# A change to a kernel

A Trainium2 kernel in raw Bass. Each change is traced through the code before it is run; then its result is given, and at the end why.

## The inputs

From the reference program:

~~~python
D_MODEL = 1024
BATCH = 1
SEQ = 512
DEPTH = 1
HEAD_DIM = 64
A_HEADS = 6
A_PATTERNS = ((128, 1), (512, 4), (2048, 16))
A_BLOCK = 128
B_HEADS = 4
B_KEY_DIM = 128
B_VAL_DIM = 64
B_CHUNK = 64
C_HEADS = 6
C_BLOCK = 256
C_TOPK = 3
C_QCHUNK = 32
N_BUCKETS = 32
MAX_DISTANCE = 2048
D_FF = 2816
CONV_WIDTH = 3
PLE_DIM = 256
EPS = 1e-6
NEG_BIG = -1e30
A_WIDTH = A_HEADS * HEAD_DIM
B_QK_WIDTH = B_HEADS * B_KEY_DIM
B_V_WIDTH = B_HEADS * B_VAL_DIM
C_WIDTH = C_HEADS * HEAD_DIM
MIX_WIDTH = A_WIDTH + B_V_WIDTH + C_WIDTH
IN_SPLIT_SIZES = (A_WIDTH, A_WIDTH, A_WIDTH, B_QK_WIDTH, B_QK_WIDTH, B_V_WIDTH, B_V_WIDTH, C_WIDTH, C_WIDTH, C_WIDTH)
IN_WIDTH = sum(IN_SPLIT_SIZES)
kernel_name = 'hybrid_dilated_hgrn2_moba_convffn'
_drawn_inputs = setup_inputs
def setup_inputs(seed: int = 0) -> dict:
    key = jax.random.key(seed)
    ks = jax.random.split(key, 17)
    f32 = jnp.float32
    def nrm(k, shape, scale):
        return jax.random.normal(k, shape, f32) * scale
    def gain(k, shape):
        return 1.0 + 0.02 * jax.random.normal(k, shape, f32)
    return {
        'x': nrm(ks[0], (BATCH, SEQ, D_MODEL), 1.0),
        'p': nrm(ks[1], (DEPTH, BATCH, SEQ, PLE_DIM), 1.0),
        'rel_bias': nrm(ks[2], (A_HEADS + C_HEADS, N_BUCKETS), 0.5),
        'norm_mix': gain(ks[3], (DEPTH, D_MODEL)),
        'w_in': nrm(ks[4], (DEPTH, D_MODEL, IN_WIDTH), D_MODEL ** -0.5),
        'w_out': nrm(ks[5], (DEPTH, MIX_WIDTH, D_MODEL), MIX_WIDTH ** -0.5),
        'lower_bounds': nrm(ks[6], (DEPTH, B_QK_WIDTH), 0.1),
        'hgrn_gnorm': gain(ks[7], (DEPTH, B_VAL_DIM)),
        'norm_ffn': gain(ks[8], (DEPTH, D_MODEL)),
        'w_up': nrm(ks[9], (DEPTH, D_MODEL, 2 * D_FF), D_MODEL ** -0.5),
        'conv_w': nrm(ks[10], (DEPTH, CONV_WIDTH, 2 * D_FF), CONV_WIDTH ** -0.5),
        'conv_b': nrm(ks[11], (DEPTH, 2 * D_FF), 0.01),
        'w_down': nrm(ks[12], (DEPTH, D_FF, D_MODEL), D_FF ** -0.5),
        'norm_ple': gain(ks[13], (DEPTH, D_MODEL)),
        'w_pe': nrm(ks[14], (DEPTH, PLE_DIM, D_MODEL), PLE_DIM ** -0.5),
        'w_pg': nrm(ks[15], (DEPTH, D_MODEL, D_MODEL), D_MODEL ** -0.5),
        'norm_final': gain(ks[16], (D_MODEL,)),
    }
def setup_inputs(seed=0):
    import zlib
    import numpy as np
    out = dict(_drawn_inputs(seed))
    spreads = {}
    factors = {'norm_mix': 6.067,
     'hgrn_gnorm': 8.0,
     'norm_ffn': 15.294,
     'conv_b': 29.46,
     'norm_ple': 200.0,
     'norm_final': 23.335,
     'w_pg': 22.928,
     'p': 8.0,
     'w_pe': 8.0}
    for name, (base, spread) in spreads.items():
        noise = np.random.default_rng([zlib.crc32(name.encode()), seed]).standard_normal(out[name].shape)
        drawn = base * np.exp(spread * noise) if base else spread * noise
        out[name] = __import__('jax').numpy.asarray(drawn.astype(out[name].dtype))
    for name, factor in factors.items():
        out[name] = (out[name] * factor).astype(out[name].dtype)
    return out
~~~

## The kernel

This version passes the check below. Parts that the changes do not touch are left out, as marked.

~~~python
from contextlib import ExitStack
import numpy as np
import concourse.bass as bass
from concourse import mybir
ALU = mybir.AluOpType
ACT = mybir.ActivationFunctionType
F32 = mybir.dt.float32
F32R = mybir.dt.float32r
I32 = mybir.dt.int32
P = 128
SEQ = 512
D = 1024
KT = D // P
TT = SEQ // P
HEAD = 64
FF = 2816
FT = FF // P
PLE = 256
EPS = 1e-6
# ... lines 20 to 32 left out
UNITS = []
GROUPS = []
def _unit(matrix, k0, nk, c0, nc=P):
    UNITS.append((matrix, k0, nk, c0, nc))
def _group(kind, index):
    GROUPS.append((kind, index, len(UNITS) - 1))
# ... lines 39 to 51 left out
    for _kind, _a, _c in (("q", A_Q, C_Q), ("k", A_K, C_K), ("v", A_V, C_V)):
# ... lines 53 to 55 left out
for _f in range(KT):
# ... lines 57 to 59 left out
for _j in range(FT):
# ... lines 61 to 63 left out
    _group("value", _j)
DOWN = len(UNITS)
for _f in range(KT):
    for _k0 in range(0, FT, KT):
        _unit("w_down", _k0, min(KT, FT - _k0), _f * P)
    _group("x", 2 * KT + _f)
PE_UNITS = len(UNITS)
# ... lines 71 to 84 stand in the diff
PROBS = 5
TURNED = 5
# ... lines 87 to 99 left out
TICK_SLOTS = range(B_OUT_SLOT + 1, B_OUT_SLOT + 1 + TICKS // TT)
# ... lines 101 to 108 left out
    here = sum(k <= values_place(slot) for k in tick_places(slot)) if slot in TICK_SLOTS else 0
    return TT * sum(s < slot for s in TICK_SLOTS) + here
def split_late(slot):
    return TICK_SLOTS[0] < slot < PROJ - 1
# ... lines 113 to 145 left out
def build(nc, a, out):
    bias_dram = nc.dram_tensor("bias_table", [HEADS, TABLE], F32, kind="Internal").ap()
    with ExitStack() as ctx:
        def sb(name, shape, dt=F32, stack=ctx):
            return stack.enter_context(nc.sbuf_tensor(name, shape, dt))
        def sem(name):
            return ctx.enter_context(nc.semaphore(name))
        sb("before_x", [P, 32])
        x_t = sb("x_t", [P, KT, SEQ])
        h_hi = sb("h_hi", [P, KT, SEQ], F32R)
        h_lo = sb("h_lo", [P, KT, SEQ], F32R)
        raw = sb("raw", [P, RAW, 1024])
        w_hi = sb("w_hi", [P, SPLIT, 1024], F32R)
        w_lo = sb("w_lo", [P, SPLIT, 1024], F32R)
        square = sb("square", [P, 4 * P])
        ident, ones, half_ones, flip = (square[:, i * P:(i + 1) * P] for i in range(4))
        sumsq = sb("sumsq", [P, SEQ])
        scratch = sb("scratch", [P, 4, SEQ])
        r_row = sb("r_row", [P, SEQ])
        vec_cols = sb("vec_cols", [P, 4 * KT + 1])
        conv_cols = sb("conv_cols", [P, 4, 2 * FT])
        eps_col = sb("eps_col", [P, 1])
# ... lines 168 to 174 stand in the diff
        k_lo = sb("k_lo", [P, 3, 2, SEQ], F32R, mixing)
        v_tok = sb("v_tok", [P, 3, TT, P], F32, mixing)
        v_t = sumsq
# ... lines 178 to 190 left out
        bias = sb("bias", [P, 2, 2, SEQ], F32, mixing)
# ... lines 192 to 210 left out
        conv_g = sb("conv_g", [P, 3, SEQ])
        conv_v = sb("conv_v", [P, 3, SEQ])
        p_hi = sb("p_hi", [P, 2, SEQ], F32R)
        p_lo = sb("p_lo", [P, 2, SEQ], F32R)
        mlp = ExitStack()
# ... lines 216 to 229 stand in the diff
        ident_in, square_in, masks_in, vec_in, conv_in, table_in = (
            sem(s) for s in ("ident_in", "square_in", "masks_in", "vec_in", "conv_in", "table_in"))
        x_in = [sem(f"x_in{t}") for t in range(TT)]
        filled = sem("filled")
        vec_turned, vec_ready, conv_turned, conv_ready = (
            sem(s) for s in ("vec_turned", "vec_ready", "conv_turned", "conv_ready"))
        x_kept_dve, x_kept_act = sem("x_kept_dve"), sem("x_kept_act")
        table_sum, table_ready, table_out = sem("table_sum"), sem("table_ready"), sem("table_out")
        x_turned, x_ready, sq_ready, sumsq_ready = (sem(s) for s in ("x_turned", "x_ready", "sq_ready", "sumsq_ready"))
# ... lines 239 to 241 left out
        squares_summed, root_chain, root_ready = sem("squares_summed"), sem("root_chain"), sem("root_ready")
# ... lines 243 to 251 left out
        bias_in = [sem("bias_in0"), sem("bias_in1")]
        scored, logits, exped, inverted, normed = (sem(s) for s in ("scored", "logits", "exped", "inverted", "normed"))
        probs_turned, probs_t_ready, weighted = (sem(s) for s in ("probs_turned", "probs_t_ready", "weighted"))
        mix_hi_ready, mix_ready = sem("mix_hi_ready"), sem("mix_ready")
        tap2_ready, tap1_ready, tap0_ready, silu_ready, prod_ready = (
            sem(s) for s in ("tap2_ready", "tap1_ready", "tap0_ready", "silu_ready", "prod_ready"))
# ... lines 258 to 268 stand in the diff
        GROUP_AT = {(g[0], g[1]): i for i, g in enumerate(GROUPS)}
        def wait_taken(eng, group, rnd=0):
            kind, index, _ = GROUPS[group]
            if kind == "x":
# ... lines 273 to 278 stand in the diff
            t = b_f if level == 0 else b_tot
            first = pair * 1024 + (0 if level == 0 else tot_at(level))
            return bass.AP(tensor=t[:, 0, :].tensor, offset=t[:, 0, :].offset + first + to[0], ap=[[2048, P], *to[1]])
        def kq_of(pair, to):
            return bass.AP(tensor=b_kq[:, 0, 0, :].tensor, offset=b_kq[:, 0, 0, :].offset + pair * 1024, ap=[[4096, P], *to])
        ATT_AT = {(b, b): b for b in range(TT)}
# ... lines 285 to 289 left out
        def _(sp):
# ... lines 291 to 314 left out
            with sp.Fori(0, UP_ROUNDS, 1) as rnd:
                for u in range(UP + UP_PEELED, UP + UP_PEELED + UP_ROUND):
                    load_unit(u, rnd)
            for u in range(DOWN, N_UNITS):
                load_unit(u)
# ... lines 320 to 333 stand in the diff
                at = k * nc_cols + c
                hi, lo = w_hi[:, slot, at:at + P], w_lo[:, slot, at:at + P]
                pe.matmul(bank, hi, x_hi, start=first, stop=False)
                pe.matmul(bank, hi, x_lo, start=False, stop=False)
                return pe.matmul(bank, lo, x_hi, start=False, stop=last)
            def wait_h(stage, k):
                pe.wait_ge(h_lo_ready, stage * KT + k + 1)
            def begin_unit(u, group, rnd=0):
                pe.wait_ge(wlo_ready, rnd * UP_ROUND + (u + 1))
                if group >= 2:
                    wait_taken(pe, group - 2, rnd)
            def sum_squares(stage):
                pe.wait_ge(sumsq_ready, KT * stage)
                pe.matmul(turned[0][:, :], ones, sumsq[:, :], start=True, stop=True).then_inc(squares_summed, 1)
# ... lines 348 to 567 left out
            for u in range(DOWN, PE_UNITS):
# ... lines 569 to 574 left out
                for k in range(nk):
                    if f == 0:
                        pe.wait_ge(act_ready, k0 + k + 1)
                    mm = products(acc[group % 2][:, :], u % SPLIT, k, P, 0, act_hi[:, k0 + k, :], act_lo[:, k0 + k, :],
                                  k0 + k == 0, k0 + k == FT - 1)
                mm.then_inc(unit_done, 1)
                if u == DOWN + 8:
                    pe.wait_ge(p_in, 16)
                    for c in range(2):
# ... lines 584 to 641 stand in the diff
            for i, name in enumerate(("norm_mix", "norm_ffn", "norm_ple", "norm_final")):
                src = a[name] if name == "norm_final" else a[name][0]
                act.dma_start(vec_rows[i * KT:(i + 1) * KT, :], src.rearrange("(k p) -> k p", p=P)).then_inc(vec_in, 16)
            act.dma_start(vec_rows[4 * KT:4 * KT + 1, :].rearrange("o (h c) -> o h c", h=2),
                          a["hgrn_gnorm"].rearrange("(o u) c -> o u c", u=1).to_broadcast([1, 2, HEAD])).then_inc(vec_in, 16)
# ... lines 647 to 669 left out
            def root(stage):
                v, guess = scratch[:, 0, :], scratch[:, 1, :]
                act.wait_ge(squares_summed, stage)
                act.activation(v, turned[0][:, :], ACT.Identity, bias=eps_col[:, :], scale=1.0 / D).then_inc(root_chain, 1)
                act.wait_ge(root_chain, 3 * stage - 2)
                act.activation(guess, v, ACT.Ln).then_inc(root_chain, 1)
                act.wait_ge(root_chain, 3 * stage - 1)
                act.activation(guess, guess, ACT.Exp, scale=-0.5).then_inc(root_chain, 1)
            def take(group, rnd=0):
# ... lines 679 to 701 left out
                elif kind in ("gate", "value"):
# ... lines 703 to 705 left out
                    if i >= 3:
                        if kind == "gate":
                            act.wait_ge(prod_ready, rnd * UP_PAIRS + (i - 2))
                        else:
                            act.wait_ge(act_ready, rnd * UP_PAIRS + (i - 2))
                    wait_taken(act, group, rnd)
                    col = bass.ds(rnd * UP_PAIRS + c, 1)
                    act.activation(dst, scratch[:, n % 3, :], ACT.Identity, bias=conv_cols[:, 3, col],
                                   scale=conv_cols[:, 2, col]).then_inc(tap2_ready, 1)
# ... lines 715 to 723 stand in the diff
                    return
                if n == 0:
# ... lines 726 to 728 left out
                own = slice(n * HEAD, (n + 1) * HEAD)
# ... lines 730 to 741 left out
            def spread_chunks(pair):
                act.wait_ge(b_kept, kept_after(2 * MASKED_LEVELS + pair))
                for half in range(2):
                    rows, cols = slice(half * HEAD, (half + 1) * HEAD), slice(half * HEAD, (half + 1) * HEAD)
# ... lines 746 to 748 left out
            def b_square(pair):
                act.wait_ge(b_out, pair + 1)
                act.activation(b_f[:, pair, SEQ:2 * SEQ], outs[pair][:, :], ACT.Square).then_inc(b_squared, 1)
            def b_rstd_of(pair):
                v, r = b_tot[:, pair, 0:SEQ], b_tot[:, pair, SEQ:2 * SEQ]
                act.wait_ge(b_summed, pair + 1)
                act.activation(v, turned[1 - pair][:, :], ACT.Identity, bias=eps_col[:, :], scale=1.0 / HEAD).then_inc(b_var, 1)
                act.wait_ge(b_var, pair + 1)
# ... lines 757 to 772 stand in the diff
                keys = (tile_of(n) + 1) * P
                act.wait_ge(logits, n + 1)
                act.activation(probs[:, n % PROBS, 0:keys], probs[:, n % PROBS, 0:keys], ACT.Exp, scale=-1.0,
                               bias=row_min[:, n:n + 1], accum_out=row_sum[:, n:n + 1]).then_inc(exped, 1)
# ... lines 777 to 835 left out
            def beside_unit(u):
# ... lines 837 to 842 left out
                if u == UP + 1:
                    root(1)
                    act.preload_act_table(ACT.Silu)
# ... lines 846 to 860 stand in the diff
                if kind not in (None, "x"):
# ... lines 862 to 873 left out
                if u == DOWN + 10:
# ... lines 875 to 927 stand in the diff
                _, _, nk, _, ncol = UNITS[u]
                dve.wait_ge(whi_ready, rnd * UP_ROUND + (u + 1))
                dve.tensor_tensor(w_lo[:, u % SPLIT, 0:nk * ncol], raw[:, u % RAW, 0:nk * ncol],
                                  w_hi[:, u % SPLIT, 0:nk * ncol].bitcast(F32), ALU.subtract).then_inc(wlo_ready, 1)
# ... lines 932 to 939 left out
                def link(ins):
                    n[0] += 1
                    ins.then_inc(newton, 1)
                    dve.wait_ge(newton, n[0])
# ... lines 944 to 961 left out
            def root_step(stage):
                v, guess = scratch[:, 0, :], scratch[:, 1, :]
                dve.wait_ge(root_chain, 3 * stage)
                dve.tensor_tensor(v, v, guess, ALU.mult).then_inc(root_ready, 1)
                dve.wait_ge(root_ready, 3 * stage - 2)
                dve.tensor_tensor(v, v, guess, ALU.mult).then_inc(root_ready, 1)
                dve.wait_ge(root_ready, 3 * stage - 1)
                dve.scalar_tensor_tensor(out=r_row[:, :], in0=v, scalar=-3.0, in1=guess, op0=ALU.add, op1=ALU.mult)\
                   .then_inc(root_ready, 1)
                dve.wait_ge(root_ready, 3 * stage)
            def times_r(out, bank):
                return dve.tensor_tensor(out, bank, r_row[:, :], ALU.mult)
            def take(group, rnd=0):
# ... lines 975 to 998 left out
                elif kind == "k":
                    if i:
                        dve.wait_ge(k_ready, 4 * i)
                    times_r(scratch[:, 1, :], bank[:, :]).then_inc(acc_taken, 1)
                elif kind == "x":
                    dve.tensor_tensor(x_t[:, i % KT, :], bank[:, :], x_t[:, i % KT, :], ALU.add).then_inc(x_ready, 1)
                elif kind in ("gate", "value"):
                    n = 2 * i + (kind == "value")
# ... lines 1007 to 1016 stand in the diff
                    lo_x(i // KT, i % KT)
                elif kind == "z":
                    z, log1p = scratch[:, i % 2, :], scratch[:, 2 + i % 2, :]
                    part = slice((i % 2) * SEQ, (i % 2 + 1) * SEQ)
# ... lines 1021 to 1040 left out
            def split_piece(slot, hh):
                kind, i, _ = GROUPS[GROUP_OF[slot - 1]]
                own, other = (slice(h * HEAD, (h + 1) * HEAD) for h in (hh, 1 - hh))
                if kind == "q" and 0 <= hh < 2:
                    dve.wait_ge(q_hi_ready, 2 * i + hh + 1)
                    dve.tensor_tensor(q_both[other, i % 3, hh, :], scratch[own, 0, :],
                                      q_both[own, i % 3, hh, :].bitcast(F32), ALU.subtract).then_inc(q_ready, 1)
                elif kind == "k" and 0 <= hh < 2:
                    dve.wait_ge(k_hi_ready, 2 * i + hh + 1)
# ... lines 1050 to 1068 stand in the diff
                dve.wait_ge(prod_ready, count)
                dve.tensor_copy(hi, value).then_inc(act_hi_ready, 1)
                dve.wait_ge(act_hi_ready, count)
                dve.tensor_tensor(lo, value, hi.bitcast(F32), ALU.subtract).then_inc(act_ready, 1)
            def decayed(n):
                level, pair = n // 2, n % 2
                dve.wait_ge(b_scored, n - 1)
                if level == 1:
                    dve.wait_ge(f_ready, B_HEADS)
                    ins = dve.tensor_tensor(b_q[:, pair, :], b_q[:, pair, :], b_f[:, pair, :], ALU.mult)
# ... lines 1079 to 1218 left out
            def beside_unit(u):
# ... lines 1220 to 1223 left out
                if u == UP + 1:
                    root_step(1)
                if u - 1 in GROUP_OF:
                    take(GROUP_OF[u - 1])
# ... lines 1228 to 1234 stand in the diff
                if u == 4:
                    finish_table()
                if UP + 2 < u <= DOWN + 1 and (u - UP) % 2 == 1:
                    split_act((u - UP) // 2 - 1)
                if u <= PROJ and not beside:
                    mixers(u)
                if u == DOWN + 10:
# ... lines 1242 to 1255 stand in the diff
                for u in range(UP + UP_PEELED, UP + UP_PEELED + UP_ROUND):
                    take(GROUP_OF[u - 1], rnd)
                    split_lo(u + 2, rnd)
# ... lines 1259 to 1318 stand in the diff
            pool.wait_ge(filled, 1)
            for hh in range(2):
                other = slice((1 - hh) * HEAD, (2 - hh) * HEAD)
# ... lines 1322 to 1375 left out
~~~

## The check

Each version is built for the chip and then run in the instruction-level simulator with its race detector on. The run must end, and the outputs must be finite and agree with the reference within bounds. A version can fail by a data race, a semaphore race, a deadlock, NaN or inf, wrong values, a read of memory that it has not written, or a refusal by the build. The simulator fills memory that was never written with NaN and refuses most reads of bytes that still belong to an earlier tile.

## Change 1, to the kernel above

~~~diff
--- before.py
+++ after.py
@@ -71,14 +71,16 @@
 for _c in range(2):
     _unit("w_pe", 0, PLE // P, _c * 512, 512)
 PG = len(UNITS)
-for _f in range(KT):
-    _unit("w_pg", 0, KT, _f * P)
-    _group("ple", _f)
+for _c in range(2):
+    for _k0 in range(0, KT, 2):
+        _unit("w_pg", _k0, 2, _c * 512, 512)
 N_UNITS = len(UNITS)
 UP_PEELED, UP_ROUND = 8, 6
 UP_PAIRS = UP_ROUND // 2
 UP_ROUNDS = (2 * FT - UP_PEELED) // UP_ROUND
 assert UP_PEELED + UP_ROUNDS * UP_ROUND == 2 * FT
+OWN_PG = 5
+PIECES = 2 * SEQ // P
 RAW = 3
 SPLIT = 3
 TURN_LAG, VALUE_LAG = 4, 5
@@ -168,7 +170,9 @@
         stat = sb("stat", [P, 4, TT])
         stat_bits = sb("stat_bits", [P, 2, TT], I32)
         parts = sb("parts", [P, TT, KT])
-        sb("after_small", [P, 40])
+        r_tok = sb("r_tok", [P, TT])
+        last_parts = sb("last_parts", [P, TT, 3])
+        sb("after_small", [P, 40 - 4 * TT])
         mixing = ExitStack()
         q_both = sb("q_both", [P, 3, 2, SEQ], F32R, mixing)
         k_both = sb("k_both", [P, 3, 2, SEQ], F32R, mixing)
@@ -216,14 +220,15 @@
         act_hi = sb("act_hi", [P, FT, SEQ], F32R, mlp)
         act_lo = sb("act_lo", [P, FT, SEQ], F32R, mlp)
         mlp.close()
-        pe_out = sb("pe_out", [P, KT, SEQ])
+        pe_out = sb("pe_out", [P, TT, D])
         y_rows = sb("y_rows", [P, TT, D])
-        gain_row = sb("gain_row", [P, D])
+        pg_hi = sb("pg_hi", [P, OWN_PG, 1024], F32R)
+        pg_lo = sb("pg_lo", [P, OWN_PG, 1024], F32R)
+        gain_row = conv_v[:, 0:2, :].rearrange("p a n -> p (a n)")
         p_rows = conv_g[:, 0:2, :].rearrange("p a n -> p (a n)").rearrange("p (t c) -> p t c", t=TT)
         banks = [ctx.enter_context(nc.psum_tensor(f"bank{i}", [P, 512], F32)) for i in range(8)]
         acc, score, turned, outs = banks[0:2], banks[2:4], banks[4:6], banks[6:8]
         PE_BANK = (2, 3, 6, 7)
-        HALF_BANKS = ((banks[3], banks[7]), (banks[4], banks[5]))
         raw_full = [sem(f"raw_full{i}") for i in range(RAW)]
         whi_ready, wlo_ready, unit_done = sem("whi_ready"), sem("wlo_ready"), sem("unit_done")
         acc_taken = sem("acc_taken")
@@ -258,11 +263,12 @@
         act_hi_ready, act_ready = sem("act_hi_ready"), sem("act_ready")
         p_in, p_turned, p_hi_ready, p_ready = (sem(s) for s in ("p_in", "p_turned", "p_hi_ready", "p_ready"))
         pe_done, pe_kept, sig_ready, gated = sem("pe_done"), sem("pe_kept"), sem("sig_ready"), sem("gated")
-        gain_in, y_turned, y_kept, y_squared = (sem(s) for s in ("gain_in", "y_turned", "y_kept", "y_squared"))
-        half_done, half_taken, half_sig, half_gated, half_x, half_turned, half_kept = (
-            sem(s) for s in ("half_done", "half_taken", "half_sig", "half_gated", "half_x", "half_turned", "half_kept"))
-        mean_sum, mean_ready, y_ln, y_guess, y_rstd = (
-            sem(s) for s in ("mean_sum", "mean_ready", "y_ln", "y_guess", "y_rstd"))
+        rows_turned, rows_dve, rows_act = sem("rows_turned"), sem("rows_dve"), sem("rows_act")
+        tok_var, tok_ln, tok_guess, tok_newton = (sem(s) for s in ("tok_var", "tok_ln", "tok_guess", "tok_newton"))
+        pg_done, gain_in, y_added, y_squared, y_gained = (
+            sem(s) for s in ("pg_done", "gain_in", "y_added", "y_squared", "y_gained"))
+        mean_sum, mean_ready, y_ln, y_guess, y_rstd, y_root = (
+            sem(s) for s in ("mean_sum", "mean_ready", "y_ln", "y_guess", "y_rstd", "y_root"))
         y_dve, y_act, stored = (sem(s) for s in ("y_dve", "y_act", "stored"))
         block = ctx.enter_context(nc.Block())
         GROUP_OF = {g[2]: i for i, g in enumerate(GROUPS)}
@@ -273,6 +279,10 @@
                 eng.wait_ge(x_ready, index - KT + 1)
             else:
                 eng.wait_ge(acc_taken, rnd * UP_ROUND + sum(g[0] != "x" for g in GROUPS[:group + 1]))
+        def pg_tiles(w):
+            if w < OWN_PG:
+                return pg_hi[:, w, :], pg_lo[:, w, :]
+            return w_hi[:, (PG + w) % SPLIT, :], w_lo[:, (PG + w) % SPLIT, :]
         def tot_at(level):
             return 1024 - (2048 >> level)
         def tot_of(level, pair, to):
@@ -320,14 +330,18 @@
                 if u == DOWN + RAW:
                     sp.wait_ge(prod_ready, FT)
                     sp.dma_start(p_rows, a["p"][0, 0].rearrange("(t p) c -> p t c", p=P)).then_inc(p_in, 16)
-                if u == PG + RAW:
-                    sp.wait_ge(unit_done, PE_UNITS)
-                    sp.dma_start(gain_row[:, :], a["norm_final"].rearrange("(o d) -> o d", o=1).to_broadcast([P, D]))\
+                    sp.wait_ge(act_ready, FT)
+                    sp.dma_start(gain_row, a["norm_final"].rearrange("(o d) -> o d", o=1).to_broadcast([P, D]))\
                       .then_inc(gain_in, 16)
-            for t, done, count in ((0, y_dve, 1), (1, y_act, 1), (2, y_dve, 2), (3, y_act, 2)):
-                sp.wait_ge(done, count)
+            for t in range(TT - 1):
+                sp.wait_ge(y_act, t + 1)
+                sp.wait_ge(y_dve, t + 1)
                 sp.dma_start(out[0, t * P:(t + 1) * P, :], y_rows[:, t, :]).then_inc(stored, 16)
-            sp.wait_ge(stored, 16 * TT)
+            t = TT - 1
+            for done, cols in ((y_act, slice(0, 512)), (y_dve, slice(512, D))):
+                sp.wait_ge(done, TT)
+                sp.dma_start(out[0, t * P:(t + 1) * P, cols], y_rows[:, t, cols]).then_inc(stored, 16)
+            sp.wait_ge(stored, 16 * (TT + 1))
         @block.tensor
         def _(pe):
             def products(bank, slot, k, nc_cols, c, x_hi, x_lo, first, last):
@@ -584,58 +598,59 @@
                         for t in range(TT):
                             mm = pe.transpose(turned[c][:, t * P:(t + 1) * P], p_rows[:, t, c * P:(c + 1) * P], ident)
                     mm.then_inc(p_turned, 1)
-            for u in range(PE_UNITS, PG):
-                pe.wait_ge(wlo_ready, u + 1)
-                if u == PE_UNITS:
-                    pe.wait_ge(p_ready, 2)
-                for c in range(4):
-                    f = 4 * (u - PE_UNITS) + c
-                    if f >= 4:
-                        pe.wait_ge(pe_kept, f - 3)
-                    for k in range(2):
-                        mm = products(banks[PE_BANK[f % 4]][:, :], u % SPLIT, k, 512, c * P, p_hi[:, k, :], p_lo[:, k, :], k == 0, k == 1)
-                    mm.then_inc(unit_done if c == 3 else pe_done, 1)
-                if u == PE_UNITS:
-                    sum_squares(2)
-            def turn_result(f):
-                pe.wait_ge(x_ready, 2 * KT + f + 1)
-                if f >= 3:
-                    pe.wait_ge(y_squared, TT * (f - 2))
+            def token_products(bank, x_hi, x_lo, m_hi, m_lo, first, last):
+                pe.matmul(bank, x_hi, m_hi, start=first, stop=False)
+                pe.matmul(bank, x_hi, m_lo, start=False, stop=False)
+                return pe.matmul(bank, x_lo, m_hi, start=False, stop=last)
+            def turn_rows(f):
+                pe.wait_ge(x_ready, KT + f + 1)
+                if f >= 2:
+                    pe.wait_ge(rows_act if f % 2 else rows_dve, f // 2)
                 for t in range(TT):
-                    mm = pe.transpose(banks[(2, 3, 6)[f % 3]][:, t * P:(t + 1) * P], x_t[:, f, t * P:(t + 1) * P], ident)
-                mm.then_inc(y_turned, 1)
-            for f in range(KT - 1):
-                u, group = PG + f, GROUP_AT["ple", f]
-                begin_unit(u, group)
-                for k in range(KT):
-                    if f == 0:
-                        wait_h(2, k)
-                    if f and k == 6:
-                        turn_result(f - 1)
-                    mm = products(acc[group % 2][:, :], u % SPLIT, k, P, 0, h_hi[:, k, :], h_lo[:, k, :], k == 0, k == KT - 1)
-                mm.then_inc(unit_done, 1)
-            def turn_half(h):
-                pe.wait_ge(half_x, h + 1)
-                for bank in HALF_BANKS[h]:
-                    for t in (2 * h, 2 * h + 1):
-                        mm = pe.transpose(bank[:, t * P:(t + 1) * P], x_t[:, KT - 1, t * P:(t + 1) * P], ident)
-                    mm.then_inc(half_turned, 1)
-            u, group = N_UNITS - 1, GROUP_AT["ple", KT - 1]
-            begin_unit(u, group)
-            for h in range(2):
-                half = slice(h * SEQ // 2, (h + 1) * SEQ // 2)
-                if h:
-                    wait_taken(pe, group - 1)
-                for k in range(KT):
-                    mm = products(acc[(group + h) % 2][:, half], u % SPLIT, k, P, 0, h_hi[:, k, half], h_lo[:, k, half],
-                                  k == 0, k == KT - 1)
-                    if h and k == 2:
-                        turn_result(KT - 2)
-                    if h and k == 6:
-                        pe.wait_ge(y_squared, TT * (KT - 3))
-                        turn_half(0)
-                mm.then_inc(half_done, 1)
-            turn_half(1)
+                    mm = pe.transpose(turned[f % 2][:, t * P:(t + 1) * P], x_t[:, f, t * P:(t + 1) * P], ident)
+                mm.then_inc(rows_turned, 1)
+            def sum_tokens():
+                pe.wait_ge(sumsq_ready, KT * 2)
+                for t in range(TT):
+                    mm = pe.matmul(banks[0][:, t:t + 1], sumsq[:, t * P:(t + 1) * P], ones[:, 0:1], start=True, stop=True)
+                mm.then_inc(squares_summed, 1)
+            pe.wait_ge(p_ready, 2)
+            for n in range(PIECES):
+                c, t = n // TT, n % TT
+                u = PE_UNITS + c
+                if t == 0:
+                    pe.wait_ge(wlo_ready, u + 1)
+                if c:
+                    pe.wait_ge(pe_kept, n - 3)
+                tokens = slice(t * P, (t + 1) * P)
+                for k in range(2):
+                    cols = slice(k * 512, (k + 1) * 512)
+                    mm = token_products(banks[PE_BANK[t]][:, :], p_hi[:, k, tokens], p_lo[:, k, tokens],
+                                        w_hi[:, u % SPLIT, cols], w_lo[:, u % SPLIT, cols], k == 0, k == 1)
+                mm.then_inc(unit_done if t == TT - 1 else pe_done, 1)
+                if n == 4:
+                    sum_tokens()
+                turn_rows(n)
+            pe.wait_ge(tok_var, 1)
+            for g in range(PIECES):
+                c, t = g // TT, g % TT
+                tokens = slice(t * P, (t + 1) * P)
+                if g in (2, 3):
+                    pe.wait_ge(pe_kept, g + 3)
+                if g >= TT:
+                    pe.wait_ge(sig_ready, g - TT + 1)
+                for cols in (slice(0, 512),) if g < PIECES - 1 else (slice(0, 256), slice(256, 512)):
+                    for k in range(KT):
+                        w = 4 * c + k // 2
+                        if t == 0 and k % 2 == 0:
+                            pe.wait_ge(wlo_ready, PG + w + 1)
+                        if g == 0:
+                            wait_h(2, k)
+                        hi, lo = pg_tiles(w)
+                        at = slice(k % 2 * 512 + cols.start, k % 2 * 512 + cols.stop)
+                        mm = token_products(banks[t][:, cols], h_hi[:, k, tokens], h_lo[:, k, tokens], hi[:, at], lo[:, at],
+                                            k == 0, k == KT - 1)
+                    mm.then_inc(pg_done, 1)
         @block.scalar
         def _(act):
             act.preload_act_table_set("natural_log_exp_and_others")
@@ -715,9 +730,6 @@
                     if kind == "value":
                         act.wait_ge(tap0_ready, rnd * UP_ROUND + n)
                         act.activation(conv_g[:, i % 3, :], conv_g[:, i % 3, :], ACT.Silu).then_inc(silu_ready, 1)
-                elif kind == "ple":
-                    wait_taken(act, group)
-                    act.activation(conv_g[:, i % 3, :], conv_g[:, i % 3, :], ACT.Sigmoid).then_inc(sig_ready, 1)
             def split_piece(slot, n):
                 kind, i, _ = GROUPS[GROUP_OF[slot - 1]]
                 if kind not in ("q", "k") or n >= 2:
@@ -757,16 +769,6 @@
                 act.activation(r, v, ACT.Ln).then_inc(b_ln, 1)
                 act.wait_ge(b_ln, pair + 1)
                 act.activation(r, r, ACT.Exp, scale=-0.5).then_inc(b_rstd, 1)
-            def square_block(f, bank, tiles):
-                if f:
-                    act.wait_ge(y_squared, TT * f)
-                for t in tiles:
-                    cols = slice(t * P, (t + 1) * P)
-                    act.activation(scratch[:, 2, cols], bank[:, cols], ACT.Square, accum_out=parts[:, t, f:f + 1])\
-                       .then_inc(y_squared, 1)
-            def square_result(f):
-                act.wait_ge(y_kept, f + 1)
-                square_block(f, banks[(2, 3, 6)[f % 3]], range(TT))
             def load_bias(pair):
                 act.dma_start(bias[:, pair % 2, :, :], bias_of(pair)).then_inc(bias_in[pair % 2], 16)
             def step_exp(n):
@@ -846,15 +848,12 @@
                 if u == PROJ - 1:
                     for n in range(2):
                         split_piece(u, n)
-                if u + 2 < N_UNITS:
+                if u + 2 < PG:
                     split_hi(u + 2)
                 if u == PE_UNITS:
                     act.preload_act_table_set("natural_log_exp_and_others")
                 if u == 1:
                     spread()
-                if u == PE_UNITS + 1:
-                    root(2)
-                    act.preload_act_table(ACT.Sigmoid)
                 if 2 <= u < 2 + B_HEADS:
                     key_of(u - 2)
                     forget_of(u - 2)
@@ -875,53 +874,85 @@
                     act.wait_ge(p_turned, 1)
                     for c in range(2):
                         act.activation(p_hi[:, c, :], turned[c][:, :], ACT.Copy).then_inc(p_hi_ready, 1)
-                if PE_UNITS <= u < PG:
-                    for c in range(4):
-                        f = 4 * (u - PE_UNITS) + c
-                        if c < 3:
-                            act.wait_ge(pe_done, 3 * (u - PE_UNITS) + c + 1)
-                        else:
-                            act.wait_ge(unit_done, u + 1)
-                        act.activation(pe_out[:, f, :], banks[PE_BANK[f % 4]][:, :], ACT.Copy).then_inc(pe_kept, 1)
-                if PG + 1 < u < N_UNITS - 1:
-                    square_result(u - 2 - PG)
             for u in range(UP + UP_PEELED):
                 beside_unit(u)
             with act.Fori(0, UP_ROUNDS, 1) as rnd:
                 for u in range(UP + UP_PEELED, UP + UP_PEELED + UP_ROUND):
                     split_hi(u + 2, rnd)
                     take(GROUP_OF[u - 1], rnd)
-            for u in range(DOWN, N_UNITS):
+            for u in range(DOWN, PE_UNITS + 1):
                 beside_unit(u)
-            def sigmoid_half(h):
-                half = conv_g[:, (KT - 1) % 3, h * SEQ // 2:(h + 1) * SEQ // 2]
-                act.wait_ge(half_taken, h + 1)
-                act.activation(half, half, ACT.Sigmoid).then_inc(half_sig, 1)
-            def square_half(h):
-                act.wait_ge(half_turned, 2 * h + 2)
-                square_block(KT - 1, HALF_BANKS[h][1], (2 * h, 2 * h + 1))
-            def guess_half(h):
-                v, guess = stat[:, 1, 2 * h:2 * h + 2], stat[:, 2, 2 * h:2 * h + 2]
-                act.wait_ge(mean_ready, h + 1)
-                act.activation(guess, v, ACT.Ln).then_inc(y_ln, 1)
-                act.wait_ge(y_ln, h + 1)
-                act.activation(guess, guess, ACT.Exp, scale=-0.5).then_inc(y_guess, 1)
-            def scale_half(h):
-                t = 2 * h + 1
-                act.wait_ge(half_kept, h + 1)
-                act.wait_ge(y_rstd, 3 * (h + 1))
-                act.activation(y_rows[:, t, :], y_rows[:, t, :], ACT.Copy, scale=stat[:, 0, t:t + 1]).then_inc(y_act, 1)
-            sigmoid_half(0)
-            square_result(KT - 3)
-            square_result(KT - 2)
-            square_half(0)
-            sigmoid_half(1)
+            def keep_pe(n):
+                if n % TT < TT - 1:
+                    act.wait_ge(pe_done, n - n // TT + 1)
+                else:
+                    act.wait_ge(unit_done, PE_UNITS + n // TT + 1)
+                act.activation(pe_out[:, n % TT, n // TT * 512:(n // TT + 1) * 512], banks[PE_BANK[n % TT]][:, :], ACT.Copy)\
+                   .then_inc(pe_kept, 1)
+            def split_pg(w):
+                u = PG + w
+                act.wait_ge(raw_full[u % RAW], 16 * (u // RAW + 1))
+                act.wait_ge(unit_done, PE_UNITS if w < OWN_PG else PG)
+                act.activation(pg_tiles(w)[0], raw[:, u % RAW, :], ACT.Copy).then_inc(whi_ready, 1)
+            def keep_rows(f):
+                act.wait_ge(rows_turned, f + 1)
+                act.activation(y_rows[:, :, f * P:(f + 1) * P], turned[f % 2][:, :].rearrange("p (t c) -> p t c", t=TT), ACT.Copy)\
+                   .then_inc(rows_act, 1)
+            def root_of_tokens():
+                v, guess = stat[:, 1, :], stat[:, 2, :]
+                act.wait_ge(squares_summed, 2)
+                act.activation(v, banks[0][:, 0:TT], ACT.Identity, bias=eps_col[:, :], scale=1.0 / D).then_inc(tok_var, 1)
+                act.wait_ge(tok_var, 1)
+                act.activation(guess, v, ACT.Ln).then_inc(tok_ln, 1)
+                act.wait_ge(tok_ln, 1)
+                act.activation(guess, guess, ACT.Exp, scale=-0.5).then_inc(tok_guess, 1)
+            def sigmoid_of(g, n, cols):
+                act.wait_ge(pg_done, n + 1)
+                if g >= 3:
+                    act.wait_ge(y_added, g - 2)
+                act.activation(conv_g[:, g % 3, cols], banks[g % TT][:, cols], ACT.Sigmoid, scale=r_tok[:, g % TT:g % TT + 1])\
+                   .then_inc(sig_ready, 1)
+            def square_of(g, n, cols):
+                c, t = g // TT, g % TT
+                act.wait_ge(y_added, n + 1)
+                if n:
+                    act.wait_ge(y_squared, n)
+                act.activation(scratch[:, 2, cols], y_rows[:, t, c * 512 + cols.start:c * 512 + cols.stop], ACT.Square,
+                               accum_out=last_parts[:, t, c + n - g:c + n - g + 1]).then_inc(y_squared, 1)
+            def scale_rows(t, root, count):
+                act.wait_ge(root, count)
+                act.wait_ge(y_gained, t + 1)
+                act.activation(y_rows[:, t, 0:512], y_rows[:, t, 0:512], ACT.Copy, scale=stat[:, 0, t:t + 1]).then_inc(y_act, 1)
+            whole, left, right = slice(0, 512), slice(0, 256), slice(256, 512)
+            for n in range(PIECES):
+                keep_pe(n)
+                if n == 5:
+                    root_of_tokens()
+                if n % 2:
+                    keep_rows(n)
+                else:
+                    split_pg(n // 2)
+            act.preload_act_table(ACT.Sigmoid)
+            act.wait_ge(tok_newton, 3)
+            for g in range(PIECES - 1):
+                sigmoid_of(g, g, whole)
+                if g < TT:
+                    split_pg(4 + g)
+                square_of(g, g, whole)
+            scale_rows(0, y_root, 1)
+            scale_rows(1, y_root, 1)
+            sigmoid_of(PIECES - 1, PIECES - 1, left)
+            scale_rows(2, y_root, 2)
+            square_of(PIECES - 1, PIECES - 1, left)
+            sigmoid_of(PIECES - 1, PIECES, right)
             act.preload_act_table_set("natural_log_exp_and_others")
-            guess_half(0)
-            scale_half(0)
-            square_half(1)
-            guess_half(1)
-            scale_half(1)
+            square_of(PIECES - 1, PIECES, right)
+            t = TT - 1
+            act.wait_ge(mean_ready, 1)
+            act.activation(stat[:, 2, t:t + 1], stat[:, 1, t:t + 1], ACT.Ln).then_inc(y_ln, 1)
+            act.wait_ge(y_ln, 1)
+            act.activation(stat[:, 2, t:t + 1], stat[:, 2, t:t + 1], ACT.Exp, scale=-0.5).then_inc(y_guess, 1)
+            scale_rows(t, y_root, 3)
         @block.vector
         def _(dve):
             def split_lo(u, rnd=0):
@@ -1007,10 +1038,6 @@
                     if n >= 3:
                         dve.wait_ge(tap0_ready, rnd * UP_ROUND + (n - 2))
                     times_r(scratch[:, n % 3, :], bank[:, :]).then_inc(acc_taken, 1)
-                elif kind == "ple":
-                    if i >= 3:
-                        dve.wait_ge(x_ready, 2 * KT + i - 2)
-                    times_r(conv_g[:, i % 3, :], bank[:, :]).then_inc(acc_taken, 1)
             def use(group, rnd=0):
                 kind, i, unit = GROUPS[group]
                 if kind == "x":
@@ -1050,19 +1077,6 @@
                     dve.tensor_copy(k_both[other, i % 3, hh, :], k_both[own, i % 3, hh, :].bitcast(F32)).then_inc(k_ready, 1)
                     dve.tensor_tensor(k_lo[own, i % 3, hh, :], scratch[own, 1, :], k_both[own, i % 3, hh, :].bitcast(F32),
                                       ALU.subtract).then_inc(k_ready, 1)
-            def add_gated(f):
-                dve.wait_ge(sig_ready, f + 1)
-                dve.wait_ge(pe_kept, f + 1)
-                g = conv_g[:, f % 3, :]
-                dve.tensor_tensor(g, g, pe_out[:, f, :], ALU.mult).then_inc(gated, 1)
-                dve.wait_ge(gated, f + 1)
-                dve.tensor_tensor(x_t[:, f, :], x_t[:, f, :], g, ALU.add).then_inc(x_ready, 1)
-            def keep_result(f):
-                dve.wait_ge(y_turned, f + 1)
-                cols = slice(f * P, (f + 1) * P)
-                dve.tensor_tensor(y_rows[:, :, cols], banks[(2, 3, 6)[f % 3]][:, :].rearrange("p (t c) -> p t c", t=TT),
-                                  gain_row[:, cols].rearrange("p (o c) -> p o c", o=1).to_broadcast([P, TT, P]), ALU.mult)\
-                   .then_inc(y_kept, 1)
             def split_act(j, rnd=0):
                 count, value = rnd * UP_PAIRS + (j + 1), conv_v[:, j % 3, :]
                 hi, lo = (t[:, bass.ds(rnd * UP_PAIRS + j, 1), :].rearrange("p o n -> p (o n)") for t in (act_hi, act_lo))
@@ -1228,7 +1242,7 @@
                 if u == PROJ - 1:
                     for hh in range(2):
                         split_piece(u, hh)
-                if u + 2 < N_UNITS and not split_late(u):
+                if u + 2 < PG and not split_late(u):
                     split_lo(u + 2)
                 if kind:
                     use(GROUP_OF[u - 1])
@@ -1242,14 +1256,6 @@
                     for c in range(2):
                         dve.wait_ge(p_hi_ready, c + 1)
                         dve.tensor_tensor(p_lo[:, c, :], turned[c][:, :], p_hi[:, c, :].bitcast(F32), ALU.subtract).then_inc(p_ready, 1)
-                if u == PE_UNITS + 1:
-                    root_step(2)
-                if u > PG:
-                    add_gated(u - 1 - PG)
-                    if u > PG + 1:
-                        if u == PG + 2:
-                            dve.wait_ge(gain_in, 16)
-                        keep_result(u - 2 - PG)
             for u in range(UP + UP_PEELED):
                 beside_unit(u)
             with dve.Fori(0, UP_ROUNDS, 1) as rnd:
@@ -1259,60 +1265,100 @@
                     use(GROUP_OF[u - 1], rnd)
                     if (u - UP) % 2 == 1:
                         split_act((u - UP) // 2 - 1, rnd)
-            for u in range(DOWN, N_UNITS):
+            for u in range(DOWN, PE_UNITS + 1):
                 beside_unit(u)
-            def take_half(h):
-                half, f = slice(h * SEQ // 2, (h + 1) * SEQ // 2), KT - 1
-                dve.wait_ge(half_done, h + 1)
-                dve.tensor_tensor(conv_g[:, f % 3, half], acc[(GROUP_AT["ple", f] + h) % 2][:, half], r_row[:, half],
-                                  ALU.mult).then_inc(half_taken, 1)
-            def gate_half(h):
-                half, f = slice(h * SEQ // 2, (h + 1) * SEQ // 2), KT - 1
-                g = conv_g[:, f % 3, half]
-                dve.wait_ge(half_sig, h + 1)
-                dve.tensor_tensor(g, g, pe_out[:, f, half], ALU.mult).then_inc(half_gated, 1)
-                dve.wait_ge(half_gated, h + 1)
-                dve.tensor_tensor(x_t[:, f, half], x_t[:, f, half], g, ALU.add).then_inc(half_x, 1)
-            def keep_half(h):
-                tiles, cols = slice(2 * h, 2 * h + 2), slice((KT - 1) * P, KT * P)
-                dve.wait_ge(half_turned, 2 * h + 1)
-                dve.tensor_tensor(y_rows[:, tiles, cols],
-                                  HALF_BANKS[h][0][:, h * SEQ // 2:(h + 1) * SEQ // 2].rearrange("p (t c) -> p t c", t=2),
-                                  gain_row[:, cols].rearrange("p (o c) -> p o c", o=1).to_broadcast([P, 2, P]), ALU.mult)\
-                   .then_inc(half_kept, 1)
-            def mean_half(h):
-                tiles = slice(2 * h, 2 * h + 2)
-                dve.wait_ge(y_squared, TT * (KT - 1) + 2 * (h + 1))
-                dve.tensor_reduce(out=stat[:, 0, tiles], in_=parts[:, tiles, :], axis=mybir.AxisListType.X, op=ALU.add)\
-                   .then_inc(mean_sum, 1)
-                dve.wait_ge(mean_sum, h + 1)
-                dve.tensor_scalar(stat[:, 1, tiles], stat[:, 0, tiles], 1.0 / D, EPS, ALU.mult, ALU.add).then_inc(mean_ready, 1)
-            def root_half(h):
-                y, v, guess, t = (stat[:, n, 2 * h:2 * h + 2] for n in range(4))
-                dve.wait_ge(y_guess, h + 1)
-                dve.tensor_tensor(t, v, guess, ALU.mult).then_inc(y_rstd, 1)
-                dve.wait_ge(y_rstd, 3 * h + 1)
-                dve.scalar_tensor_tensor(out=t, in0=t, scalar=-0.5, in1=guess, op0=ALU.mult, op1=ALU.mult).then_inc(y_rstd, 1)
-                dve.wait_ge(y_rstd, 3 * h + 2)
-                dve.scalar_tensor_tensor(out=y, in0=t, scalar=1.5, in1=guess, op0=ALU.add, op1=ALU.mult).then_inc(y_rstd, 1)
-            def scale_half(h):
-                dve.wait_ge(half_kept, h + 1)
-                dve.wait_ge(y_rstd, 3 * (h + 1))
-                dve.tensor_scalar(y_rows[:, 2 * h, :], y_rows[:, 2 * h, :], stat[:, 0, 2 * h:2 * h + 1], None, ALU.mult)\
-                   .then_inc(y_dve, 1)
-            take_half(0)
-            keep_result(KT - 2)
-            gate_half(0)
-            keep_half(0)
-            take_half(1)
-            mean_half(0)
-            gate_half(1)
-            root_half(0)
-            scale_half(0)
-            keep_half(1)
-            mean_half(1)
-            root_half(1)
-            scale_half(1)
+            def split_pg(w):
+                hi, lo = pg_tiles(w)
+                dve.wait_ge(whi_ready, PG + w + 1)
+                dve.tensor_tensor(lo, raw[:, (PG + w) % RAW, :], hi.bitcast(F32), ALU.subtract).then_inc(wlo_ready, 1)
+            def keep_rows(f):
+                dve.wait_ge(rows_turned, f + 1)
+                dve.tensor_copy(y_rows[:, :, f * P:(f + 1) * P], turned[f % 2][:, :].rearrange("p (t c) -> p t c", t=TT))\
+                   .then_inc(rows_dve, 1)
+            def root_of_tokens():
+                v, guess, t = (stat[:, n, :] for n in (1, 2, 3))
+                dve.wait_ge(tok_guess, 1)
+                dve.tensor_tensor(t, v, guess, ALU.mult).then_inc(tok_newton, 1)
+                dve.wait_ge(tok_newton, 1)
+                dve.tensor_tensor(t, t, guess, ALU.mult).then_inc(tok_newton, 1)
+                dve.wait_ge(tok_newton, 2)
+                dve.scalar_tensor_tensor(out=r_tok[:, :], in0=t, scalar=-3.0, in1=guess, op0=ALU.add, op1=ALU.mult)\
+                   .then_inc(tok_newton, 1)
+            def add_gated(g, n, cols):
+                c, t = g // TT, g % TT
+                here = slice(c * 512 + cols.start, c * 512 + cols.stop)
+                dve.wait_ge(sig_ready, n + 1)
+                dve.wait_ge(pe_kept, g + 1)
+                if g == 0:
+                    dve.wait_ge(rows_act, KT // 2)
+                    dve.wait_ge(rows_dve, KT // 2)
+                dve.tensor_tensor(conv_g[:, g % 3, cols], conv_g[:, g % 3, cols], pe_out[:, t, here], ALU.mult).then_inc(gated, 1)
+                dve.wait_ge(gated, n + 1)
+                dve.tensor_tensor(y_rows[:, t, here], y_rows[:, t, here], conv_g[:, g % 3, cols], ALU.add).then_inc(y_added, 1)
+            def gain_rows(t):
+                dve.wait_ge(y_squared, t + 1)
+                dve.tensor_tensor(y_rows[:, t, 0:512], y_rows[:, t, 0:512], gain_row[:, 0:512], ALU.mult).then_inc(y_gained, 1)
+            root_links = [0]
+            def root_of(t0, t1):
+                y, v, guess, t = (stat[:, n, t0:t1] for n in range(4))
+                bits = stat_bits[:, :, t0:t1]
+                def link(ins):
+                    root_links[0] += 1
+                    ins.then_inc(y_rstd, 1)
+                    dve.wait_ge(y_rstd, root_links[0])
+                dve.wait_ge(y_squared, TT + t1)
+                link(dve.tensor_tensor(v, last_parts[:, t0:t1, 0], last_parts[:, t0:t1, 1], ALU.add))
+                link(dve.tensor_scalar(v, v, 1.0 / D, EPS, ALU.mult, ALU.add))
+                link(dve.tensor_scalar(bits[:, 0, :], v.bitcast(I32), 1, None, ALU.logical_shift_right))
+                link(dve.tensor_scalar(bits[:, 1, :], bits[:, 0, :], -1.0, float(0x5F3759DF), ALU.mult, ALU.add))
+                first = bits[:, 1, :].bitcast(F32)
+                for step in range(3):
+                    y0 = first if step == 0 else guess
+                    link(dve.tensor_tensor(t, v, y0, ALU.mult))
+                    link(dve.scalar_tensor_tensor(out=t, in0=t, scalar=-0.5, in1=y0, op0=ALU.mult, op1=ALU.mult))
+                    if step < 2:
+                        link(dve.scalar_tensor_tensor(out=guess, in0=t, scalar=1.5, in1=y0, op0=ALU.add, op1=ALU.mult))
+                    else:
+                        dve.scalar_tensor_tensor(out=y, in0=t, scalar=1.5, in1=y0, op0=ALU.add, op1=ALU.mult).then_inc(y_root, 1)
+            def finish_rows(t, root, count):
+                dve.wait_ge(root, count)
+                dve.scalar_tensor_tensor(out=y_rows[:, t, 512:D], in0=y_rows[:, t, 512:D], scalar=stat[:, 0, t:t + 1],
+                                         in1=gain_row[:, 512:D], op0=ALU.mult, op1=ALU.mult).then_inc(y_dve, 1)
+            whole, left, right = slice(0, 512), slice(0, 256), slice(256, 512)
+            for n in range(0, PIECES, 2):
+                keep_rows(n)
+                split_pg(n // 2)
+            root_of_tokens()
+            for g in range(PIECES - 1):
+                add_gated(g, g, whole)
+                if g < TT:
+                    split_pg(4 + g)
+                if g == 1:
+                    dve.wait_ge(gain_in, 16)
+                if 1 <= g <= TT:
+                    gain_rows(g - 1)
+                if g == 5:
+                    root_of(0, 2)
+                    finish_rows(0, y_root, 1)
+                    finish_rows(1, y_root, 1)
+            root_of(2, 3)
+            add_gated(PIECES - 1, PIECES - 1, left)
+            add_gated(PIECES - 1, PIECES, right)
+            finish_rows(2, y_root, 2)
+            t = TT - 1
+            y, v, guess, turn = (stat[:, n, t:t + 1] for n in range(4))
+            dve.wait_ge(y_squared, PIECES + 1)
+            dve.tensor_reduce(out=stat[:, 3, t:t + 1], in_=last_parts[:, t:t + 1, :], axis=mybir.AxisListType.X, op=ALU.add)\
+               .then_inc(mean_sum, 1)
+            dve.wait_ge(mean_sum, 1)
+            dve.tensor_scalar(v, stat[:, 3, t:t + 1], 1.0 / D, EPS, ALU.mult, ALU.add).then_inc(mean_ready, 1)
+            dve.wait_ge(y_guess, 1)
+            dve.tensor_tensor(turn, v, guess, ALU.mult).then_inc(tok_newton, 1)
+            dve.wait_ge(tok_newton, 4)
+            dve.scalar_tensor_tensor(out=turn, in0=turn, scalar=-0.5, in1=guess, op0=ALU.mult, op1=ALU.mult).then_inc(tok_newton, 1)
+            dve.wait_ge(tok_newton, 5)
+            dve.scalar_tensor_tensor(out=y, in0=turn, scalar=1.5, in1=guess, op0=ALU.add, op1=ALU.mult).then_inc(y_root, 1)
+            finish_rows(t, y_root, 3)
         @block.gpsimd
         def _(pool):
             pool.memset(eps_col[:, :], EPS).then_inc(filled, 1)
~~~

### Trace

1. Hunks in order.
 - Units: `w_pg` becomes 8 units of 2 k-tiles × 512 columns, and the "ple" groups go. `OWN_PG = 5`, `PIECES = 8`.
 - SBUF: `r_tok`, `last_parts`, a smaller pad, `pe_out` as [P,4,1024], `pg_hi/pg_lo`, and `gain_row` as a view of `conv_v`. `HALF_BANKS` is removed.
 - Semaphores: the half_* set is replaced by `rows_*`, `tok_*`, `pg_done`, `y_added`, `y_gained` and `y_root`.
 - SP: the gain DMA moves earlier and the stores are regrouped into 5.
 - PE: token-major PE and PG products, `turn_rows` into banks 4/5, `sum_tokens` into bank 0, PG into banks 0..3.
 - ACT and DVE: unit loops end at `PE_UNITS`, followed by new tails.

2. Space. `act_hi` and `act_lo` hold 2 × 45056 = 90112 B per partition. The overlay is `pe_out` 16384 + `y_rows` 16384 + `pg_hi` 20480 + `pg_lo` 20480 = 73728 B, so it fits. `r_tok` 16 + `last_parts` 48 + pad 96 = 160 B, equal to the old pad of 40 floats.

3. Can overlay writes hit `act_hi`/`act_lo` while PE reads them? `split_pg` on ACT waits `unit_done, PE_UNITS if w < OWN_PG`, after the last down matmul. `keep_pe(0)` waits `pe_done` 1 and `keep_rows(0)` waits `rows_turned` 1, both on later PE instructions; MATMULs complete in order. DVE writes `pg_lo` after `whi_ready`, which follows ACT's wait. Closed.

4. `gain_row` over `conv_v`. At u = DOWN+3, SP has issued `load_unit(u)` before it waits `act_ready, FT`. DVE produces that count at DOWN+1, after `split_lo(DOWN+3)`, whose load is already issued. No cycle, and the last reader of `conv_v` is `split_act`. DVE waits `gain_in` 16 before `gain_rows(0)`. Closed.

5. Unit counts. The last old split is `split_hi/lo(PG-1)`, because `u + 2 < PG` fails at u = PE_UNITS. `split_pg(0)` follows with `whi_ready` PG+1. For w = 5, 6, 7 the `w_hi` slots last held units PG-1, PG-3 and PG-2; the wait `unit_done, PG` covers all three. PE units give PE_UNITS+1 at piece 3 and PG at piece 7. `keep_pe` asks `pe_done` 1, 2, 3, then unit_done, then 4, 5, 6, then unit_done. These agree.

6. PE pieces. Piece 0 uses bank 2 and unit PE_UNITS. Piece 4 reuses bank 2 after `pe_kept` 1, and piece 7 reuses bank 7 after `pe_kept` 4. Weight columns `k*512` match nc = 512. The output is tokens × columns, matching `pe_out[:, t, c*512...]`.

7. `turn_rows(f)`: `x_ready` KT+f+1 fits `index - KT + 1` for index 2*KT+f. `turned` held p data, released by `p_ready` 2. f = 2 waits `rows_dve` 1, f = 3 waits `rows_act` 1, and f = 7 waits `rows_act` 3; ACT copies the odd f and DVE the even f. ACT reads bank 5 while DVE reads bank 4, so they stay apart.

8. `sum_tokens` at n = 4 waits `sumsq_ready` 16, then writes four columns of bank 0 with start=True. The PSUM page says that this clears bits, not data, so all four columns survive. `squares_summed` reaches 2 and ACT reads it. PE waits `tok_var` 1 before g = 0 rewrites bank 0. `r_tok = (v*g*g - 3)*g` has the same form as `r_row`, so the convention is kept. ACT waits `tok_newton` 3 before it uses `r_tok`. Closed.

9. Deadlock over the tails. DVE `split_pg(0)` needs ACT `split_pg(0)`, whose own waits ask for unit PE_UNITS-1 done and its load, behind `keep_pe(0)`, which waits `pe_done` 1. PE g = 0 needs `wlo_ready` up to PG+4, reached after DVE `keep_rows(6)`. g = 4 needs weights 4..7, split beside g = 0..3: ACT issues `split_pg(4+g)` before `square_of(g)`, and DVE issues its part after `add_gated(g)`. At g = 5 `root_of(0, 2)` waits `y_squared` 6, met by ACT's square 5. ACT's `scale_rows(0, y_root, 1)` comes after square 6; DVE has issued the root before `add_gated(6)`. No cycle.

10. Tail values. `last_parts` index c+n-g is 0 or 1 for g < 7; g = 7 gives 1 (n = 7) and 2 (n = 8), and the three-element reduce for t = 3 uses all of them. Tiles 0..2 use columns 0 and 1. The gain is applied to columns 0:512 after the square, and to columns 512:1024 in `finish_rows`. `y_root` reaches 1, 2, 3, all from DVE. SP waits for both halves of each tile, and the total 16*5 matches 5 stores.

11. PG banks: g = 2, 3 wait `pe_kept` 5, 6, the last reads of banks 2 and 3. g = 4..7 wait `sig_ready` 1..4, which releases banks 0..3. `conv_g` slot g%3 waits `y_added` g-2. Whole pieces are safe: ACT reads bank t only after `pg_done` for the piece, and PE's next piece is in another bank.

12. The last piece, g = 7, t = 3. PE runs cols 0:256 into `banks[3]`, increments `pg_done` to 8, then goes directly to cols 256:512 of `banks[3]` and increments to 9. Does PE wait between the two halves? Its only waits at g = 7 are `if g >= TT: pe.wait_ge(sig_ready, g - TT + 1)` (sig_ready 4), before the column loop; t is not 0, so nothing is waited inside it.
 ACT `sigmoid_of(7, 7, left)` waits `pg_done` 8 and `y_added` 5, then reads `banks[3][:, 0:256]`. Neither wait covers the right half; that is `pg_done` 9, asked only by the second sigmoid.
 So a ScalarE read and TensorE writes in bank 3 on all four quadrants are unordered. The right half is 8 × 3 = 24 matmuls of 256 columns, a wide window for the read.

13. Do disjoint columns excuse it? The Trainium skill's PSUM page says no: two engines in one bank and quadrant collide even at disjoint columns, with an error raised and reads returning wrong data. The removed version put its two halves in different banks, `acc[(group + h) % 2]`, and gave DVE and ACT separate `HALF_BANKS`; the new split drops that separation. ACT's earlier `scale_rows(0)` and `scale_rows(1)` may delay the read, but nothing orders it after the right half.

14. Weighing. Addresses, counts and values close elsewhere. The single fault is the bank-3 overlap at g = 7: PE writes columns 256:512 while ACT may read 0:256. The forecast is a PSUM bank conflict reported as a data race. The doubt is whether the detector judges by bank or by bytes; by bytes alone, this version would pass.

Verdict before the run: it fails with a data race (chance of passing: 30 in 100).

### Result

The version failed with a data race.

~~~text
PsumBankConflict: PSUM bank conflict (core 0): Activation READ(bank3) and the earlier PE WRITE(bank3) both use PSUM bank 3, partitions 0-31, and nothing orders them: the earlier instruction is PE instruction #3511 and engine Activation is only synchronized with PE instructions through #3487.
Prior Instruction I-3639 :  PE Matmult out=[dt.float32@bank3_set+256:[[512, 128], [1, 256]]] in=[dt.float32r@w_hi_set+1792:[[3072, 128], [1, 256]], dt.float32r@h_lo_set+3968:[[4096, 128], [1, 128]]] start_tensor_calc=False stop_tensor_calc=True tile_size=(128, 128) tile_position=(0, 0)  update:S[pg_done]++1
Current Instruction I-4636 : ACT Activation wait:S[y_added]>=5 out=[dt.float32@conv_g_set+512:[[1536, 128], [1, 256]]] in=[dt.float32@bank3_set:[[512, 128], [1, 256]], 0, dt.float32@r_tok_set+3:[[4, 128], [1, 1]], 0] func=ActivationFunctionType.Sigmoid  update:S[sig_ready]++1
~~~

## Trying a fix

Steps 12 and 13 found this. PE #3511 is the last write at bank3+256; Activation, known through #3487, lacks exactly the 24 right-half matmuls while reading from column 0. The right half needs another bank: banks[7] is free once `pe_kept` reaches 8.

~~~diff
--- before.py
+++ after.py
@@ -638,4 +638,6 @@
                 if g in (2, 3):
                     pe.wait_ge(pe_kept, g + 3)
+                if g == PIECES - 1:
+                    pe.wait_ge(pe_kept, PIECES)
                 if g >= TT:
                     pe.wait_ge(sig_ready, g - TT + 1)
@@ -649,5 +651,5 @@
                         hi, lo = pg_tiles(w)
                         at = slice(k % 2 * 512 + cols.start, k % 2 * 512 + cols.stop)
-                        mm = token_products(banks[t][:, cols], h_hi[:, k, tokens], h_lo[:, k, tokens], hi[:, at], lo[:, at],
+                        mm = token_products(banks[7 if cols.start else t][:, cols], h_hi[:, k, tokens], h_lo[:, k, tokens], hi[:, at], lo[:, at],
                                             k == 0, k == KT - 1)
                     mm.then_inc(pg_done, 1)
@@ -911,5 +913,5 @@
                 if g >= 3:
                     act.wait_ge(y_added, g - 2)
-                act.activation(conv_g[:, g % 3, cols], banks[g % TT][:, cols], ACT.Sigmoid, scale=r_tok[:, g % TT:g % TT + 1])\
+                act.activation(conv_g[:, g % 3, cols], banks[7 if cols.start else g % TT][:, cols], ACT.Sigmoid, scale=r_tok[:, g % TT:g % TT + 1])\
                    .then_inc(sig_ready, 1)
             def square_of(g, n, cols):
~~~

PE writes the right half into bank 7 while ACT reads the left half from bank 3. Both sides choose the bank by `cols.start`, which is nonzero only for that half. The new wait asks for 8 `pe_kept` increments, all of which `keep_pe` gives before the first sigmoid, so it adds no cycle. No space or other count changes. What remains is a second fault in the long new tail that the first one hid. Chance of passing: 82 in 100.

The patched version passed the check.

The pass confirms that with the right half in bank 7 no conflict or second fault remains in the check; the patched version was not run on a chip. The patch cures the fault and keeps the overlap of the left sigmoid with the right-half matmuls. The `pe_kept` wait adds no order: `sig_ready` 4 already follows all eight `keep_pe` copies on ACT. The run did not test the hunks singly, so it proves neither that wait needed nor needless.

## Why change 1 failed

The deciding rule is in the Trainium skill's PSUM page and the message: two engines unordered in one bank and quadrant conflict, even at disjoint columns. Before the change, the halves' products alternated between the two `acc` banks, so the read of one half and the writes of the other never met in a bank.

A chip can be harmed (not run): the page reports PSUM_COLLISION, status 1004, and wrong data in colliding reads when the accesses coincide.

The trace in hindsight. Step 12 decided it, and step 13 supplied the bank rule and noted that the removed code alternated banks. Step 14's doubt whether the detector judges by bank or bytes is settled: columns 0:256 and 256:512 are disjoint and it still objects. The counts in steps 5, 9 and 11 recompute. The reuse waits of `raw` inside `load_unit` are left out, so steps 4 and 9 lean on them for the loads; the patched version's pass is consistent with them.

To carry over. When one PSUM tile is split into column halves so that a reader can start on the first while TensorE fills the second, check that the halves sit in different banks, or that a semaphore orders the read against the second half's writes. Disjoint columns of one bank and quadrant give no protection.
